# A change to a kernel

A Trainium2 kernel in raw Bass. Each change is traced through the code before it is run; then its result is given, and at the end why.

## The inputs

From the reference program:

~~~python
D_MODEL = 1024
BATCH = 1
SEQ = 256
DEPTH = 1
D_MIX = D_MODEL
D_POOL = D_MIX // 2
POOL_WINDOWS = (2, 4, 8, 16)
N_POOL_GROUPS = len(POOL_WINDOWS)
POOL_GROUP = D_POOL // N_POOL_GROUPS
D_ATTN = D_MIX - D_POOL
HEAD_DIM = 64
N_HEADS = D_ATTN // HEAD_DIM
DILATED_PATTERNS = ((128, 1), (512, 4), (2048, 16))
Q_BLOCK = 128
N_EXPERTS = 32
TOP_K = 4
D_EXPERT = D_MODEL
SWIGLU_LIMIT = 7.0
SWIGLU_ALPHA = 1.702
EPS = 1e-5
NEG_INF = -1e30
kernel_name = 'hybrid_pool_dilated_attn_moe'
_drawn_inputs = setup_inputs
def setup_inputs(seed: int = 0) -> dict:
    key = jax.random.key(seed)
    ks = jax.random.split(key, 14)
    f32 = jnp.float32
    d_in = D_POOL + 3 * D_ATTN
    nrm = lambda k, shape, scale: jax.random.normal(k, shape, f32) * scale
    return {
        'x': nrm(ks[0], (BATCH, SEQ, D_MODEL), 1.0),
        'g_mix': 1.0 + nrm(ks[1], (DEPTH, D_MODEL), 0.02),
        'w_in': nrm(ks[2], (DEPTH, D_MODEL, d_in), D_MODEL ** -0.5),
        'w_pool': nrm(ks[3], (DEPTH, N_POOL_GROUPS, POOL_GROUP, POOL_GROUP), POOL_GROUP ** -0.5),
        'pool_scale': 1.0 + nrm(ks[4], (DEPTH, D_POOL), 0.02),
        'w_out': nrm(ks[5], (DEPTH, D_MIX, D_MODEL), D_MIX ** -0.5),
        'g_ffn': 1.0 + nrm(ks[6], (DEPTH, D_MODEL), 0.02),
        'w_router': nrm(ks[7], (DEPTH, D_MODEL, N_EXPERTS), D_MODEL ** -0.5),
        'b_router': nrm(ks[8], (DEPTH, N_EXPERTS), 0.01),
        'w_gu': nrm(ks[9], (DEPTH, N_EXPERTS, D_MODEL, 2 * D_EXPERT), D_MODEL ** -0.5),
        'b_gu': nrm(ks[10], (DEPTH, N_EXPERTS, 2 * D_EXPERT), 0.01),
        'w_down': nrm(ks[11], (DEPTH, N_EXPERTS, D_EXPERT, D_MODEL), D_EXPERT ** -0.5),
        'b_down': nrm(ks[12], (DEPTH, N_EXPERTS, D_MODEL), 0.01),
        'g_final': 1.0 + nrm(ks[13], (D_MODEL,), 0.02),
    }
def setup_inputs(seed=0):
    import zlib
    import numpy as np
    out = dict(_drawn_inputs(seed))
    spreads = {}
    factors = {'b_gu': 8.0, 'b_down': 8.0, 'g_final': 2.745}
    for name, (base, spread) in spreads.items():
        noise = np.random.default_rng([zlib.crc32(name.encode()), seed]).standard_normal(out[name].shape)
        drawn = base * np.exp(spread * noise) if base else spread * noise
        out[name] = __import__('jax').numpy.asarray(drawn.astype(out[name].dtype))
    for name, factor in factors.items():
        out[name] = (out[name] * factor).astype(out[name].dtype)
    return out
~~~

## The kernel

This version passes the check below. Parts that the changes do not touch are left out, as marked.

~~~python
from contextlib import ExitStack
import concourse.bass as bass
import numpy as np
from concourse import mybir
F32 = mybir.dt.float32
F32R = mybir.dt.float32r
I32 = mybir.dt.int32
U32 = mybir.dt.uint32
ALU = mybir.AluOpType
ACT = mybir.ActivationFunctionType
AX = mybir.AxisListType
P = 128
T, D = 256, 1024
TT = T // P
DC = D // P
DP = 512
DA = 512
H, HD = 8, 64
WINDOWS = (2, 4, 8, 16)
PATTERNS = ((128, 1), (512, 4), (2048, 16))
E, K, FE = 32, 4, 1024
LIMIT, ALPHA, EPS = 7.0, 1.702, 1e-5
NEG = -1e30
SLOTS = 64
PAD = 16
# ... lines 26 to 39 stand in the diff
def constants():
    c = np.zeros((P, N_CONST), np.float32)
    def put(name, a):
        lo, hi = _AT[name]
        c[:a.shape[0], lo:hi] = a
    r = np.arange(P)
# ... lines 46 to 59 stand in the diff
                 w_gu, b_gu, w_down, b_down, g_final, consts, out):
    KB = 1024
    with ExitStack() as ctx:
        def sem(name):
            return ctx.enter_context(nc.semaphore(name))
# ... lines 65 to 67 left out
        def at(name, shape, dt, off):
            size = 4
            for s in shape[1:]:
                size *= s
            assert off + size <= arena_bytes, (name, off, size)
# ... lines 73 to 127 stand in the diff
            for s in shape[1:]:
                size *= s
            top[0] += (size + 31) // 32 * 32
            return at(name, shape, dt, top[0] - (size + 31) // 32 * 32)
# ... lines 132 to 146 stand in the diff
        i8 = small("i8", [P, TT, 8], U32)
        i4 = small("i4", [P, TT, K])
        nv1 = small("nv1", [P, TT])
# ... lines 150 to 164 left out
        ps = ctx.enter_context(nc.psum_tensor("ps", [P, 8, 512], F32))
# ... lines 166 to 168 left out
        def c_(name, rows=P):
            lo, hi = _AT[name]
            return cst[0:rows, lo:hi]
        def bc(ap, *dims):
            return ap.broadcast_to(list(dims))
# ... lines 174 to 180 stand in the diff
        out_weighted, out_ready = sem("out_weighted"), [sem(f"out_ready{t}") for t in range(TT)]
        stored = sem("stored")
        squares, inv_ready, rstd_ready, scaled = sem("squares"), sem("inv_ready"), sem("rstd_ready"), sem("scaled")
# ... lines 184 to 202 stand in the diff
            sem("top_ready"), sem("exp4_done"), sem("mask_ready"), sem("ranked"), sem("comb_ready"),
            sem("comb_turned"))
        rounds_ready, ysc_zeroed, dispT_zeroed, comb2_zeroed = (
            sem("rounds_ready"), sem("ysc_zeroed"), sem("dispT_zeroed"), sem("comb2_zeroed"))
        unit_used = sem("unit_used")
        bias_turned, biasT_ready, bias_added = sem("bias_turned"), sem("biasT_ready"), sem("bias_added")
        gu_copied, outputs_ready = sem("gu_copied"), sem("outputs_ready")
        gu_turned, gate_clipped, up_clipped = sem("gu_turned"), sem("gate_clipped"), sem("up_clipped")
        sig_done, gsig_done, act_ready = sem("sig_done"), sem("gsig_done"), sem("act_ready")
        disp_ready, gated_ready, gathered, xT_ready = (
            sem("disp_ready"), sem("gated_ready"), sem("gathered"), sem("xT_ready"))
        pair_copied, disp_turned, dispT_ready = sem("pair_copied"), sem("disp_turned"), sem("dispT_ready")
        scattered, added, pair_taken = sem("scattered"), sem("added"), sem("pair_taken")
# ... lines 216 to 220 left out
        def buffer(half, k):
            return (half * ITER_U + PRE_U + k) % RAW
# ... lines 223 to 239 stand in the diff
                else:
                    u = first - GU_U
# ... lines 242 to 265 stand in the diff
            def iteration(j, half, last):
                i = j * 2 + half
                a = pair_of(i) * 2
                nxt = pair_of(i + 1) * 2
                for k in range(EARLY, ITER_U + (0 if last else EARLY)):
# ... lines 271 to 273 left out
                    sp.wait_ge(unit_used, i * ITER_U + PRE_U + at_ - RAW + 1)
# ... lines 275 to 293 left out
        def _(pool):
            steps = [0]
            def link(ins):
                steps[0] += 1
                ins.then_inc(pool_step, 1)
                pool.wait_ge(pool_step, steps[0])
# ... lines 300 to 314 left out
            pool.tensor_tensor(mixT[:, 4:8, :], mixT[:, 4:8, :], uT[:, :, PAD:W], ALU.subtract).then_inc(pooled_ready, 1)
            pool.wait_ge(attended, 2)
            pool.memset(ysc[:, 0, :], 0.0).then_inc(ysc_zeroed, 1)
# ... lines 318 to 324 stand in the diff
            pool.wait_ge(gfin_loaded, 16)
            pool.wait_ge(added, last_pair * 4 + 6 + TT)
            pool.tensor_tensor(outs[:, 0, :], acc[:, 0, :], gfin[:], ALU.mult).then_inc(out_weighted, 1)
        @block.scalar
        def _(act):
# ... lines 330 to 386 stand in the diff
            def turned_scaled(t):
                act.wait_ge(h2_turned, 2 * t + 1)
                for c in range(4):
                    ins = act.activation(h2T[:, c, t * P:(t + 1) * P], ps[:, 4 + 2 * t, c * P:(c + 1) * P], ACT.Copy,
                                         scale=vecT[:, DC + 4 + c:DC + 5 + c])
                ins.then_inc(h2T_act, 1)
            def root(t):
                act.wait_ge(inv_ready, t + 2)
                act.activation(rs[:, t:t + 1], inv[:, t:t + 1], ACT.Sqrt).then_inc(rstd_ready, 1)
            sum_squares(0)
            turned_scaled(0)
            root(0)
# ... lines 399 to 409 stand in the diff
                               ps[:, M[job], :], ACT.Copy).then_inc(xT_ready, 1)
            def gu_copy(e, half, used):
# ... lines 412 to 414 left out
                act.activation(gu[:], ps[:, GU[half]:GU[half] + 2, :].rearrange("p a b -> p (a b)"),
                               ACT.Copy).then_inc(gu_copied, 1)
# ... lines 417 to 431 left out
            def iteration(i, last):
# ... lines 433 to 438 left out
                if not last:
                    gu_copy(i * 2 + 2, 0, used(i, 10))
# ... lines 441 to 447 stand in the diff
                iteration(i, False)
            iteration(last_pair, True)
            for t in range(TT):
                act.wait_ge(added, last_pair * 4 + 6 + TT + 2 * t)
                act.activation(junk3[t][:], acc[:, t, :], ACT.Square, accum_out=ssq[:, t:t + 1]).then_inc(squares, 1)
            for t in range(TT):
                act.wait_ge(inv_ready, 4 + t)
                act.activation(rs[:, t:t + 1], inv[:, t:t + 1], ACT.Sqrt).then_inc(rstd_ready, 1)
            act.wait_ge(rstd_ready, 4)
            act.wait_ge(out_weighted, 1)
            act.activation(outs[:, 0, :], outs[:, 0, :], ACT.Copy, scale=rs[:, 0:1]).then_inc(out_ready[0], 1)
        @block.vector
        def _(dve):
            steps = [0]
            def link(ins):
# ... lines 463 to 518 stand in the diff
                                ps[:, 4 + n % 4, :]).then_inc(prT_dve, 1)
# ... lines 520 to 546 left out
            def normalise(t):
                dve.wait_ge(rstd_ready, t + 2)
                dve.scalar_tensor_tensor(out=h2[:, t, :], in0=acc[:, t, :], scalar=rs[:, t:t + 1], in1=gffn[:],
                                         op0=ALU.mult, op1=ALU.mult).then_inc(scaled, 1)
            def top(t):
                dve.wait_ge(logits, t + 1)
                link(dve.scalar_tensor_tensor(out=lg[:, t, :], in0=ps[:, t, 0:E], scalar=rs[:, t:t + 1],
                                              in1=brt[:], op0=ALU.mult, op1=ALU.add))
                link(dve.max(v8[:, t, :], lg[:, t, :]))
                link(dve.max_index(i8[:, t, :], v8[:, t, :], lg[:, t, :]))
            add_mixer(0, 0, 2, 1).then_inc(added, 1)
# ... lines 558 to 563 stand in the diff
            add_mixer(1, 1, 2, 3).then_inc(added, 1)
# ... lines 565 to 569 left out
            dve.tensor_scalar(nv1[:], v8[:, :, 0], -1.0, None, ALU.mult).then_inc(top_ready, 1)
# ... lines 571 to 616 left out
            link(dve.tensor_scalar(over[:], c_("limits"), most[:, 0:1], None, ALU.is_lt))
# ... lines 618 to 677 left out
            dve.wait_ge(rstd_ready, 5)
            dve.tensor_scalar(outs[:, 1, :], outs[:, 1, :], rs[:, 1:2], None, ALU.mult).then_inc(out_ready[1], 1)
        @block.tensor
        def _(pe):
            def mm(out_, lhsT, rhs, start=True, stop=True, shared=False):
                return pe.matmul(out_, lhsT, rhs, start=start, stop=stop, skip_group_check=shared)
# ... lines 684 to 741 stand in the diff
                    rows = slice((h % 2) * HD, (h % 2 + 1) * HD)
                    per = 512 // keys
# ... lines 744 to 778 stand in the diff
                    out_ = ps[:, bank + h // 4, (h % 4) * (HD + 1):(h % 4 + 1) * (HD + 1)]
                    for kb in range(tile + 1):
# ... lines 781 to 802 stand in the diff
            project(0, 1, range(4, DC)).then_inc(projected, 1)
            project(1, 0, range(4, DC)).then_inc(projected, 1)
# ... lines 805 to 828 left out
            for m in range(DC):
                for h in range(2):
                    col = 2 * m + h
                    src = bgu[:, h * FE:(h + 1) * FE].rearrange("e (u q r) -> e u r q", q=P, r=4)[:, m // 4, m % 4, :]
# ... lines 833 to 850 left out
            def gu_unit(half, c, s, value):
# ... lines 852 to 854 left out
                for b in range(2):
# ... lines 856 to 862 stand in the diff
                pe.wait_ge(raw_loaded[s], value)
                for r in range(4):
                    m = 4 * u + r
# ... lines 866 to 872 stand in the diff
                for m in range(DC):
                    ins = pe.transpose(ps[:, M[m // 4], (m % 4) * P:(m % 4 + 1) * P],
                                       gu[:].rearrange("p (u q r) -> p u r q", q=P, r=4)[:, m // 4, m % 4, :], c_("ident"))
                ins.then_inc(gu_turned, 1)
            def scatter(t):
                for h in range(2):
                    rows = slice(h * SLOTS, (h + 1) * SLOTS)
                    for a in range(2):
# ... lines 881 to 887 stand in the diff
                pe.wait_ge(xT_ready, c // 4 + 1)
# ... lines 889 to 973 left out
~~~

## The check

Each version is built for the chip and then run in the instruction-level simulator with its race detector on. The run must end, and the outputs must be finite and agree with the reference within bounds. A version can fail by a data race, a semaphore race, a deadlock, NaN or inf, wrong values, a read of memory that it has not written, or a refusal by the build. The simulator fills memory that was never written with NaN and refuses most reads of bytes that still belong to an earlier tile.

## Change 1, to the kernel above

~~~diff
--- before.py
+++ after.py
@@ -26,14 +26,16 @@
 N_IN = DP + 3 * DA
 UW = 2048
 RAW = 8
+PLACE = (4, 5, 2, 3, 6, 7, 0, 1)
+HALF = N_IN // 2
 GU_U, DN_U = 4, 2
 EARLY = RAW - GU_U
 ITER_U = 2 * (GU_U + DN_U)
 PRE_U = GU_U
 PAIRS = E // 2
 _AT, _n = {}, 0
-for _name, _w in (("ident", P), ("earlier", P), ("ones", P), ("stack", SLOTS), ("slots", SLOTS), ("experts", E),
-                  ("limits", 4), ("count0", P), ("count1", 2 * P), ("invcount", 4 * PAD)):
+for _name, _w in (("ident", P), ("earlier", P), ("ones", P), ("slots", SLOTS), ("experts", E),
+                  ("limits", 4), ("lncount0", P), ("lncount1", 2 * P), ("invcount", 4 * PAD)):
     _AT[_name] = (_n, _n + _w)
     _n += _w
 N_CONST = _n
@@ -46,14 +48,14 @@
     put("ident", np.eye(P))
     put("earlier", r[:, None] < r[None, :])
     put("ones", np.ones((P, P)))
-    put("stack", np.concatenate([np.eye(SLOTS)] * 2))
     put("slots", np.tile(np.arange(SLOTS), (P, 1)))
     put("experts", np.tile(np.arange(E), (P, 1)))
     put("limits", np.tile([SLOTS, 2 * SLOTS, 3 * SLOTS, T], (P, 1)))
     diff = np.arange(T)[:, None] - np.arange(T)[None, :]
     seen = sum(((diff >= 0) & (diff % d == 0) & (diff // d <= w // d)).astype(np.float32) for w, d in PATTERNS)
-    put("count0", seen[:P, :P])
-    put("count1", seen[P:])
+    lncount = np.where(seen > 0, np.log(np.maximum(seen, 1)), NEG)
+    put("lncount0", lncount[:P, :P])
+    put("lncount1", lncount[P:])
     put("invcount", np.tile(np.concatenate([1.0 / np.minimum(np.arange(PAD) + 1.0, w) for w in WINDOWS]), (P, 1)))
     return c
 def hybrid_layer(nc, x, g_mix, w_in, w_pool, pool_scale, w_out, g_ffn, w_router, b_router,
@@ -73,55 +75,51 @@
             return nc.alloc_sbuf_tensor_at(name, shape, dt, offset=base + off)
         W = PAD + T
         raw = at("raw", [P, RAW, 2, UW], F32, 0)
-        acc = at("acc", [P, TT, D], F32, 144 * KB)
-        h2 = at("h2", [P, TT, D], F32, 152 * KB)
-        xT = at("xT", [P, DC, 2, SLOTS], F32, 160 * KB)
-        gu = at("gu", [P, FE], F32, 164 * KB)
-        gate = at("gate", [P, DC, SLOTS], F32, 168 * KB)
-        lin = at("lin", [P, DC, SLOTS], F32, 170 * KB)
-        sig = at("sig", [P, DC, SLOTS], F32, 172 * KB)
-        actT = at("actT", [P, 2, DC, SLOTS], F32, 176 * KB)
-        biased = at("biased", [P, DC, 2, SLOTS], F32, 180 * KB)
-        ysc = at("ysc", [P, 2, 512], F32, 184 * KB)
-        disp = at("disp", [P, TT, 2, SLOTS], F32, 189 * KB)
-        gated = at("gated", [P, TT, 2, 2, SLOTS], F32, 190 * KB)
-        dispT = at("dispT", [P, 2, TT, P], F32, 192 * KB)
-        comb2 = at("comb2", [P, TT, P], F32, 194 * KB)
-        biasT = at("biasT", [P, 2 * DC, E], F32, 195 * KB)
+        acc = at("acc", [P, TT, D], F32, 160 * KB)
+        xT = at("xT", [P, DC, 2, SLOTS], F32, 136 * KB)
+        gu = at("gu", [P, FE], F32, 140 * KB)
+        gate = at("gate", [P, DC, SLOTS], F32, 144 * KB)
+        lin = at("lin", [P, DC, SLOTS], F32, 146 * KB)
+        sig = at("sig", [P, DC, SLOTS], F32, 148 * KB)
+        actT = at("actT", [P, 2, DC, SLOTS], F32, 150 * KB)
+        biased = at("biased", [P, DC, 2, SLOTS], F32, 154 * KB)
+        dispT = at("dispT", [P, 2, TT, P], F32, 158 * KB)
+        ysc = at("ysc", [P, 2, 512], F32, 176 * KB)
+        biasT = at("biasT", [P, 2 * DC, E], F32, 180 * KB)
+        comb2 = at("comb2", [P, TT, P], F32, 182 * KB)
+        h2 = at("h2", [P, TT, D], F32, 184 * KB)
+        disp = at("disp", [P, TT, 2, SLOTS], F32, 192 * KB + 256)
+        gated = at("gated", [P, TT, 2, 2, SLOTS], F32, 193 * KB + 256)
         gfin = at("gfin", [P, D], F32, 128 * KB)
-        outs = at("outs", [P, TT, D], F32, 132 * KB)
-        junk3 = [at(f"junk3{t}", [P, D], F32, (152 + 4 * t) * KB) for t in range(TT)]
-        win = at("win", [P, DC, N_IN], F32, 0)
-        wsp = [at(f"wsp{n}", [P, 2, UW], F32R, off * KB) for n, off in enumerate((64, 80))]
-        hTh = at("hTh", [P, DC, T], F32R, 96 * KB)
-        hTl = at("hTl", [P, DC, T], F32R, 104 * KB)
-        wout = at("wout", [P, DC, D], F32, 112 * KB)
-        qT = at("qT", [P, 4, T], F32, 64 * KB)
-        kT = at("kT", [P, 4, T], F32, 68 * KB)
-        xr = at("xr", [P, TT, D], F32, 152 * KB)
-        sm1 = at("sm1", [P, H, 2 * P], F32, 152 * KB)
-        junk2 = [at(f"junk2{t}", [P, D], F32, (152 + 4 * t) * KB) for t in range(TT)]
-        junk = [at(f"junk{t}", [P, D], F32, (160 + 4 * t) * KB) for t in range(TT)]
-        pr1 = at("pr1", [P, H, 2 * P], F32, 160 * KB)
-        h2T = at("h2T", [P, DC, T], F32, 160 * KB)
-        sm0 = at("sm0", [P, H, P], F32, 168 * KB)
-        yat = at("yat", [P, TT, DA], F32, 168 * KB)
-        onehot = at("onehot", [P, TT, K, E], F32, 168 * KB)
-        weighted = at("weighted", [P, TT, K, E], F32, 169 * KB)
-        wpool = at("wpool", [P, 4, P], F32, 172 * KB)
-        neg0 = at("neg0", [P, P], F32, 174 * KB)
-        neg1 = at("neg1", [P, 2 * P], F32, 174 * KB + 512)
-        vecs = at("vecs", [2 * DC + 4, P], F32, 175 * KB + 512)
-        pr0 = at("pr0", [P, H, P], F32, 172 * KB)
-        gffn = at("gffn", [P, D], F32, 172 * KB)
-        uT = at("uT", [P, 4, W], F32, 176 * KB)
-        wsA = at("wsA", [P, 4, W], F32, 176 * KB + 16 * W)
-        wsB = at("wsB", [P, 4, W], F32, 176 * KB + 32 * W)
-        assert 48 * W <= 13 * KB
-        prT = at("prT", [P, 3 * H, P], F32, 176 * KB)
-        bgu = at("bgu", [E, 2 * FE], F32, 176 * KB)
-        mixT = at("mixT", [P, DC, T], F32, 189 * KB)
+        outs = at("outs", [P, TT, D], F32, 168 * KB)
+        junk3 = [at(f"junk3{t}", [P, D], F32, (184 + 4 * t) * KB) for t in range(TT)]
+        win = at("win", [P, 2, DC, HALF], F32, 0)
+        winl = at("winl", [P, 2, DC, HALF], F32R, 0)
+        winh = at("winh", [P, 2, DC, HALF], F32R, 64 * KB)
+        wout = at("wout", [P, DC, D], F32, 128 * KB)
+        hTh = at("hTh", [P, DC, T], F32R, 168 * KB)
+        hTl = at("hTl", [P, DC, T], F32R, 176 * KB)
+        junk = [at(f"junk{t}", [P, D], F32, (128 + 4 * t) * KB) for t in range(TT)]
+        diag = at("diag", [P, TT, P], F32, 136 * KB)
+        vecs = at("vecs", [2 * DC + 4, P], F32, 137 * KB)
+        mixT = at("mixT", [P, DC, T], F32, 0)
+        wsA = at("wsA", [P, 4, W], F32, 8 * KB)
+        wsB = at("wsB", [P, 4, W], F32, 8 * KB + 16 * W)
+        sm1 = at("sm1", [P, H, 2 * P], F32, 16 * KB + 512)
+        yat = at("yat", [P, TT, DA], F32, 16 * KB + 512)
+        sm0 = at("sm0", [P, H, P], F32, 24 * KB + 512)
+        wpool = at("wpool", [P, 4, P], F32, 28 * KB + 512)
+        uT = at("uT", [P, 4, W], F32, 184 * KB)
+        qT = at("qT", [P, 4, T], F32, 188 * KB + 256)
+        kT = at("kT", [P, 4, T], F32, 192 * KB + 256)
+        gffn = at("gffn", [P, D], F32, 192 * KB + 256)
         vau = at("vau", [P, TT, H, HD + 1], F32, 197 * KB)
+        prT = at("prT", [P, 3 * H, P], F32, 168 * KB)
+        bgu = at("bgu", [E, 2 * FE], F32, 168 * KB)
+        junk2 = [at(f"junk2{t}", [P, D], F32, (184 + 4 * t) * KB) for t in range(TT)]
+        h2T = at("h2T", [P, DC, T], F32, 128 * KB)
+        onehot = at("onehot", [P, TT, K, E], F32, 154 * KB)
+        weighted = at("weighted", [P, TT, K, E], F32, 155 * KB)
         top = [0]
         def small(name, shape, dt=F32):
             size = 4
@@ -132,15 +130,17 @@
         top[0] = 197 * KB + 4 * TT * H * (HD + 1)
         cst = small("cst", [P, N_CONST])
         wrt = small("wrt", [P, DC, E])
+        rsb = small("rsb", [P, T])
         brt = small("brt", [P, E])
         vecT = small("vecT", [P, 2 * DC + 4])
         ssq = small("ssq", [P, TT])
         inv = small("inv", [P, TT])
         rs = small("rs", [P, TT])
+        rsq = small("rsq", [P, TT])
         mxs = small("mxs", [P, 2, H])
         nmx = small("nmx", [P, 2, H])
         rden = small("rden", [P, 2, H])
-        scrap = small("scrap", [P, 1])
+        scrap = small("scrap", [P, 8])
         top[0] = 197 * KB
         lg = small("lg", [P, TT, E])
         v8 = small("v8", [P, TT, 8])
@@ -174,7 +174,8 @@
         x_loaded = [sem(f"x_loaded{t}") for t in range(TT)]
         raw_loaded = [sem(f"raw_loaded{s}") for s in range(RAW)]
         win_loaded = [sem(f"win_loaded{c}") for c in range(DC)]
-        const_loaded, vec_loaded, wout_loaded = sem("const_loaded"), sem("vec_loaded"), sem("wout_loaded")
+        ident_loaded, const_loaded, vec_loaded, wout_loaded = (
+            sem("ident_loaded"), sem("const_loaded"), sem("vec_loaded"), sem("wout_loaded"))
         wpool_loaded, router_loaded = sem("wpool_loaded"), sem("router_loaded")
         bgu_loaded, bdown_loaded = sem("bgu_loaded"), sem("bdown_loaded")
         gffn_loaded, gfin_loaded = sem("gffn_loaded"), sem("gfin_loaded")
@@ -184,19 +185,20 @@
         dve_step, pool_step = sem("dve_step"), sem("pool_step")
         vec_turned, vec_ready = sem("vec_turned"), sem("vec_ready")
         x_turned, hTh_ready, hTl_ready = sem("x_turned"), sem("hTh_ready"), sem("hTl_ready")
-        win_high, win_low, ymix_dve = sem("win_high"), sem("win_low"), sem("ymix_dve")
-        u_summed, qk_summed = sem("u_summed"), sem("qk_summed")
+        win_high, win_low, ymix_dve = (
+            [sem(f"win_high{h}") for h in range(2)], [sem(f"win_low{h}") for h in range(2)], sem("ymix_dve"))
+        diag_ready, rsb_turned, rsb_ready = sem("diag_ready"), sem("rsb_turned"), sem("rsb_ready")
+        q_summed, u_summed, k_summed = sem("q_summed"), sem("u_summed"), sem("k_summed")
         win_used, q_ready, k_ready, u_ready, v_ready = (
             sem("win_used"), sem("q_ready"), sem("k_ready"), sem("u_ready"), sem("v_ready"))
         windows_summed, means_ready = sem("windows_summed"), sem("means_ready")
         pads_ready, pooled_ready, ypool_done, ypool_ready = (
             sem("pads_ready"), sem("pooled_ready"), sem("ypool_done"), sem("ypool_ready"))
-        scores, masked, max_ready, exp_done, probs = (
-            sem("scores"), sem("masked"), sem("max_ready"), sem("exp_done"), sem("probs"))
+        scores, masked, max_ready, exp_done = sem("scores"), sem("masked"), sem("max_ready"), sem("exp_done")
         probs_turned, prT_act, prT_dve, attended, yat_ready, yat_turned, ymix_ready = (
             sem("probs_turned"), sem("prT_act"), sem("prT_dve"), sem("attended"), sem("yat_ready"),
             sem("yat_turned"), sem("ymix_ready"))
-        half_projected, half_added = sem("half_projected"), sem("half_added")
+        half_added = sem("half_added")
         projected, h2_turned, h2T_act, h2T_dve, logits = (
             sem("projected"), sem("h2_turned"), sem("h2T_act"), sem("h2T_dve"), sem("logits"))
         top_ready, exp4_done, mask_ready, ranked, comb_ready, comb_turned = (
@@ -223,17 +225,21 @@
         block = ctx.enter_context(nc.Block())
         @block.sync
         def _(sp):
+            sp.dma_start(cst[:, 0:P], consts[:, 0:P]).then_inc(ident_loaded, 16)
             for t in range(TT):
                 sp.dma_start(acc[:, t, :], x[0, t * P:(t + 1) * P, :]).then_inc(x_loaded[t], 16)
-            sp.dma_start(cst[:], consts).then_inc(const_loaded, 16)
             for c in range(DC):
-                sp.dma_start(win[:, c, :], w_in[0, c * P:(c + 1) * P, :]).then_inc(win_loaded[c], 16)
-            sp.dma_start(wpool[:], w_pool[0].rearrange("g c d -> c g d")).then_inc(wpool_loaded, 16)
-            sp.dma_start(wout[:], w_out[0].rearrange("(c p) n -> p c n", p=P)).then_inc(wout_loaded, 16)
+                sp.dma_start(win[:, :, c, :], w_in[0, c * P:(c + 1) * P, :].rearrange("p (h n) -> p h n", h=2)).then_inc(
+                    win_loaded[c], 16)
+                if c == 1:
+                    sp.dma_start(cst[:, P:N_CONST], consts[:, P:N_CONST]).then_inc(const_loaded, 16)
             sp.dma_start(wrt[:], w_router[0].rearrange("(c p) e -> p c e", p=P)).then_inc(router_loaded, 16)
             sp.dma_start(brt[:], b_router.broadcast_to([P, E])).then_inc(router_loaded, 16)
+            sp.wait_ge(rsb_turned, 1)
+            sp.wait_ge(squares, 2)
+            sp.dma_start(wout[:], w_out[0].rearrange("(c p) n -> p c n", p=P)).then_inc(wout_loaded, 16)
             def load(e, first, s):
-                dst = raw[:, s].rearrange("p r n -> p (r n)")
+                dst = raw[:, PLACE[s]].rearrange("p r n -> p (r n)")
                 if first < GU_U:
                     src = w_gu[0, bass.ds(e, 1), 2 * first * P:2 * (first + 1) * P, :].rearrange(
                         "a (p r) n -> p (a r n)", r=2)
@@ -242,24 +248,26 @@
                     src = w_down[0, bass.ds(e, 1), 4 * u * P:4 * (u + 1) * P, :].rearrange(
                         "a (p r) n -> p (a r n)", r=4)
                 sp.dma_start(dst, src).then_inc(raw_loaded[s], 16)
-            for c in range(PRE_U):
-                sp.wait_ge(win_low, 2 * c + 2)
-                load(0, c, c)
-            sp.wait_ge(win_used, DC)
+            sp.wait_ge(u_summed, 1)
+            load(0, 0, 0)
+            load(0, 1, 1)
+            sp.dma_start(wpool[:], w_pool[0].rearrange("g c d -> c g d")).then_inc(wpool_loaded, 16)
+            sp.wait_ge(win_used, 1)
+            load(0, 2, 2)
+            load(0, 3, 3)
+            load(1, 0, 4)
             load(1, 1, 5)
-            load(1, 2, 6)
             sp.wait_ge(scores, 2)
-            load(1, 0, 4)
-            sp.wait_ge(probs_turned, 6)
             sp.dma_start(gffn[:], g_ffn.broadcast_to([P, D])).then_inc(gffn_loaded, 16)
-            sp.wait_ge(half_projected, 1)
-            load(1, 3, 7)
             sp.wait_ge(attended, 2)
             sp.dma_start(bgu[:], b_gu[0]).then_inc(bgu_loaded, 16)
             sp.wait_ge(ysc_zeroed, 1)
             for h in range(2):
                 sp.dma_start(ysc[h * SLOTS:h * SLOTS + E, 0, :], b_down[0, :, h * 512:(h + 1) * 512]).then_inc(bdown_loaded, 16)
             sp.wait_ge(projected, 3)
+            load(1, 2, 6)
+            load(1, 3, 7)
+            sp.wait_ge(logits, 2)
             sp.dma_start(gfin[:], g_final.rearrange("(a n) -> a n", a=1).broadcast_to([P, D])).then_inc(gfin_loaded, 16)
             sp.wait_ge(rounds_ready, 1)
             last_two = sp.snap(sp.value_load(further[0:1, 0:1], min_val=0, max_val=T // SLOTS - 1) * (PAIRS // 2) + (PAIRS // 2 - 1))
@@ -318,7 +326,7 @@
             pool.wait_ge(projected, 3)
             pool.memset(comb2[:], 0.0).then_inc(comb2_zeroed, 1)
             pool.memset(dispT[:, 1, :, :], 0.0).then_inc(dispT_zeroed, 1)
-            pool.wait_ge(scaled, 2 * TT)
+            pool.wait_ge(scaled, TT)
             pool.memset(ysc[:, 1, :], 0.0).then_inc(ysc_zeroed, 1)
             pool.wait_ge(rounds_ready, 1)
             last_pair = pool.snap(pool.value_load(further[0:1, 0:1], min_val=0, max_val=T // SLOTS - 1) * PAIRS + (PAIRS - 1))
@@ -330,57 +338,68 @@
             act.dma_start(vecs[0:DC, :], g_mix.rearrange("a (c p) -> (a c) p", p=P)).then_inc(vec_loaded, 16)
             act.dma_start(vecs[DC:DC + 4, :], pool_scale.rearrange("a (c p) -> (a c) p", p=P)).then_inc(vec_loaded, 16)
             act.dma_start(vecs[DC + 4:2 * DC + 4, :], g_ffn.rearrange("a (c p) -> (a c) p", p=P)).then_inc(vec_loaded, 16)
-            act.wait_ge(const_loaded, 16)
-            act.activation(scrap[:], c_("ones")[:, 0:1], ACT.Sqrt)
-            for t in range(TT):
-                act.wait_ge(x_loaded[t], 16)
-            for t in range(TT):
-                act.activation(junk[t][:], acc[:, t, :], ACT.Square, accum_out=ssq[:, t:t + 1]).then_inc(squares, 1)
-            act.wait_ge(inv_ready, 1)
-            act.activation(rs[:], inv[:], ACT.Sqrt).then_inc(rstd_ready, 1)
-            def win_part(c):
-                act.wait_ge(win_loaded[c], 16)
-                if c >= 2:
-                    act.wait_ge(win_used, c - 1)
-                act.activation(wsp[c % 2][:, 0, :], win[:, c, :], ACT.Copy).then_inc(win_high, 1)
-            win_part(0)
-            act.wait_ge(vec_ready, 1)
-            for b in range(4):
+            act.wait_ge(ident_loaded, 16)
+            act.activation(scrap[:, 0:1], c_("ident")[:, 0:1], ACT.Sqrt)
+            def win_part(h, c):
+                if h == 0:
+                    act.wait_ge(win_loaded[c], 16)
+                act.activation(winh[:, h, c, :], win[:, h, c, :], ACT.Copy).then_inc(win_high[h], 1)
+            def turned_high(b):
                 act.wait_ge(x_turned, b + 1)
                 for c in (2 * b, 2 * b + 1):
                     ins = act.activation(hTh[:, c, :], ps[:, b, (c % 2) * T:(c % 2 + 1) * T], ACT.Copy,
                                          scale=vecT[:, c:c + 1])
                 ins.then_inc(hTh_ready, 1)
-            for c in range(1, DC):
-                win_part(c)
-            act.wait_ge(u_summed, 1)
-            act.activation(uT[:, :, PAD:W], ps[:, 4:6, :].rearrange("p a (b t) -> p (a b) t", b=2),
-                           ACT.Copy).then_inc(u_ready, 1)
-            act.wait_ge(qk_summed, 1)
-            act.activation(qT[:].rearrange("p c t -> p (c t)"), ps[:, 0:2, :].rearrange("p a b -> p (a b)"),
+            act.wait_ge(vec_ready, 1)
+            turned_high(0)
+            win_part(0, 0)
+            turned_high(1)
+            turned_high(2)
+            turned_high(3)
+            win_part(0, 1)
+            for t in range(TT):
+                act.wait_ge(x_loaded[t], 16)
+                act.activation(junk[t][:], acc[:, t, :], ACT.Square, accum_out=ssq[:, t:t + 1]).then_inc(squares, 1)
+            win_part(1, 0)
+            win_part(0, 2)
+            act.wait_ge(inv_ready, 1)
+            act.activation(rs[:], inv[:], ACT.Sqrt).then_inc(rstd_ready, 1)
+            win_part(1, 1)
+            for c in range(3, DC):
+                win_part(0, c)
+                win_part(1, c - 1)
+            win_part(1, DC - 1)
+            act.activation(scrap[:, 1:2], c_("ident")[:, 0:1], ACT.Exp)
+            act.wait_ge(q_summed, 1)
+            act.activation(qT[:].rearrange("p c t -> p (c t)"), ps[:, 6:8, :].rearrange("p a b -> p (a b)"),
                            ACT.Copy).then_inc(q_ready, 1)
-            def exps(tile, pr, sm):
+            def exps(tile, sm):
                 act.wait_ge(max_ready, tile + 1)
                 for s in range(H):
-                    ins = act.activation(pr[:, s, :], sm[:, s, :], ACT.Exp, bias=nmx[:, tile, s:s + 1])
+                    ins = act.activation(sm[:, s, :], sm[:, s, :], ACT.Exp, bias=nmx[:, tile, s:s + 1])
                 ins.then_inc(exp_done, 1)
             act.wait_ge(windows_summed, 1)
             for g, w in enumerate(WINDOWS):
                 ins = act.activation(mixT[:, 4 + g, PAD:T], (wsA, wsB)[g % 2][:, g, 2 * PAD:W], ACT.Copy, scale=1.0 / w)
             ins.then_inc(means_ready, 1)
-            exps(0, pr1, sm1)
-            act.wait_ge(ypool_done, 1)
-            for g in range(4):
-                ins = act.activation(mixT[:, g, :], ps[:, 6 + g // 2, (g % 2) * T:(g % 2 + 1) * T], ACT.Copy,
-                                     scale=vecT[:, DC + g:DC + g + 1])
-            ins.then_inc(ypool_ready, 1)
-            exps(1, pr0, sm0)
+            exps(0, sm1)
+            exps(1, sm0)
+            act.wait_ge(win_used, 1)
+            act.activation(vau[:, 1, :, 0:HD], ps[:, 3, :].rearrange("p (h d) -> p h d", h=H), ACT.Copy,
+                           scale=rs[:, 1:2]).then_inc(v_ready, 1)
             for n in (0, 2, 4):
                 act.wait_ge(probs_turned, n + 1)
                 act.activation(prT[:, 4 * n:4 * n + 4, :].rearrange("p a b -> p (a b)"), ps[:, 4 + n % 4, :],
                                ACT.Copy).then_inc(prT_act, 1)
+                if n == 2:
+                    act.wait_ge(ypool_done, 1)
+                    for g in range(4):
+                        ins = act.activation(mixT[:, g, :], ps[:, g // 2, (g % 2) * T:(g % 2 + 1) * T], ACT.Copy,
+                                             scale=vecT[:, DC + g:DC + g + 1])
+                    ins.then_inc(ypool_ready, 1)
             act.wait_ge(yat_turned, 1)
             act.activation(mixT[:, 4:6, :].rearrange("p a b -> p (a b)"), ps[:, 6, :], ACT.Copy).then_inc(ymix_ready, 1)
+            act.activation(scrap[:, 2:3], c_("ident")[:, 0:1], ACT.Sqrt)
             def sum_squares(t):
                 act.wait_ge(added, 1 + t)
                 act.activation(junk2[t][:], acc[:, t, :], ACT.Square, accum_out=ssq[:, t:t + 1]).then_inc(squares, 1)
@@ -399,11 +418,12 @@
             turned_scaled(1)
             sum_squares(1)
             root(1)
-            act.activation(scrap[:], c_("ones")[:, 0:1], ACT.Exp)
+            act.activation(scrap[:, 3:4], c_("ones")[:, 0:1], ACT.Exp)
             act.wait_ge(top_ready, 1)
             for t in range(TT):
                 act.activation(e4[:, t, :], v8[:, t, 0:K], ACT.Exp, bias=nv1[:, t:t + 1],
                                accum_out=s4[:, t:t + 1]).then_inc(exp4_done, 1)
+            act.activation(scrap[:, 4:5], c_("ident")[:, 0:1], ACT.Sigmoid)
             def gather_copy(job, count):
                 act.wait_ge(gathered, count)
                 act.activation(xT[:, 4 * job:4 * job + 4].rearrange("p c e s -> p (c e s)"),
@@ -441,7 +461,7 @@
                     sigmoid(i * 2 + 2)
                     y_copy(i, 1, used(i, 12))
                 else:
-                    act.activation(scrap[:], c_("ones")[:, 0:1], ACT.Sqrt)
+                    act.activation(scrap[:, 5:6], c_("ones")[:, 0:1], ACT.Sqrt)
                     act.wait_ge(unit_used, used(i, ITER_U - GU_U))
                     act.activation(ysc[0:SLOTS, 1, :], ps[0:SLOTS, Y[1], :], ACT.Copy).then_inc(outputs_ready, 1)
             with act.Fori(0, last_pair) as i:
@@ -463,56 +483,67 @@
                 steps[0] += 1
                 ins.then_inc(dve_step, 1)
                 dve.wait_ge(dve_step, steps[0])
-            dve.wait_ge(const_loaded, 16)
-            dve.tensor_scalar(neg0[:], c_("count0"), 0.0, NEG, ALU.is_equal, ALU.mult)
-            link(dve.tensor_scalar(neg1[:], c_("count1"), 0.0, NEG, ALU.is_equal, ALU.mult))
-            dve.wait_ge(squares, 2)
-            link(dve.tensor_scalar(inv[:], ssq[:], 1.0 / D, EPS, ALU.mult, ALU.add))
-            dve.reciprocal(inv[:], inv[:]).then_inc(inv_ready, 1)
-            dve.wait_ge(rstd_ready, 1)
-            for t in range(TT):
-                dve.tensor_scalar(xr[:, t, :], acc[:, t, :], rs[:, t:t + 1], None, ALU.mult).then_inc(scaled, 1)
             dve.wait_ge(vec_turned, 1)
             dve.tensor_copy(vecT[:], ps[:, 7, 0:2 * DC + 4]).then_inc(vec_ready, 1)
             dve.wait_ge(vec_ready, 1)
-            def win_rest(c):
-                dve.wait_ge(win_high, c + 1)
-                dve.tensor_tensor(wsp[c % 2][:, 1, :], win[:, c, :], wsp[c % 2][:, 0, :].bitcast(F32),
-                                  ALU.subtract).then_inc(win_low, 1)
-            win_rest(0)
-            for b in range(4):
+            def win_rest(h, c):
+                dve.wait_ge(win_high[h], c + 1)
+                dve.tensor_tensor(winl[:, h, c, :], win[:, h, c, :], winh[:, h, c, :].bitcast(F32),
+                                  ALU.subtract).then_inc(win_low[h], 1)
+            def turned_low(b):
                 dve.wait_ge(hTh_ready, b + 1)
                 for c in (2 * b, 2 * b + 1):
                     ins = dve.scalar_tensor_tensor(
                         out=hTl[:, c, :], in0=ps[:, b, (c % 2) * T:(c % 2 + 1) * T], scalar=vecT[:, c:c + 1],
                         in1=hTh[:, c, :].bitcast(F32), op0=ALU.mult, op1=ALU.subtract)
                 ins.then_inc(hTl_ready, 1)
-            for c in range(1, DC):
-                win_rest(c)
-            dve.wait_ge(qk_summed, 1)
-            dve.tensor_copy(kT[:].rearrange("p c t -> p (c t)"),
-                            ps[:, 2:4, :].rearrange("p a b -> p (a b)")).then_inc(k_ready, 1)
-            dve.wait_ge(win_used, DC)
+            turned_low(0)
+            win_rest(0, 0)
+            turned_low(1)
+            turned_low(2)
+            turned_low(3)
+            win_rest(0, 1)
+            dve.wait_ge(squares, 2)
+            link(dve.tensor_scalar(inv[:], ssq[:], 1.0 / D, EPS, ALU.mult, ALU.add))
+            dve.reciprocal(inv[:], inv[:]).then_inc(inv_ready, 1)
+            win_rest(1, 0)
+            win_rest(0, 2)
+            dve.wait_ge(rstd_ready, 1)
+            dve.tensor_scalar(rsq[:], rs[:], HD ** -0.5, None, ALU.mult)
             for t in range(TT):
-                ins = dve.tensor_copy(vau[:, t, :, 0:HD], ps[:, 6 + t, :].rearrange("p (h d) -> p h d", h=H))
-            ins.then_inc(v_ready, 1)
-            def mask_and_max(n, sm, bank, neg, keys):
+                ins = dve.tensor_scalar(diag[:, t, :], c_("ident"), rs[:, t:t + 1], None, ALU.mult)
+            ins.then_inc(diag_ready, 1)
+            win_rest(1, 1)
+            for c in range(3, DC):
+                win_rest(0, c)
+                if c == 5:
+                    dve.wait_ge(rsb_turned, 1)
+                    dve.tensor_copy(rsb[:], ps[:, 2, 0:T]).then_inc(rsb_ready, 1)
+                win_rest(1, c - 1)
+            win_rest(1, DC - 1)
+            def by_rstd(out_, bank):
+                return dve.tensor_tensor(out_, ps[:, bank:bank + 2, :].rearrange("p a (b t) -> p (a b) t", b=2),
+                                         bc(rsb[:].rearrange("p (a t) -> p a t", a=1), P, 4, T), ALU.mult)
+            dve.wait_ge(rsb_ready, 1)
+            dve.wait_ge(u_summed, 1)
+            by_rstd(uT[:, :, PAD:W], 4).then_inc(u_ready, 1)
+            dve.wait_ge(k_summed, 1)
+            by_rstd(kT[:], 0).then_inc(k_ready, 1)
+            def mask_and_max(n, sm, bank, lncount, keys):
                 dve.wait_ge(scores, n + 1)
                 dve.scalar_tensor_tensor(
                     out=sm[:], in0=ps[:, bank:bank + H * keys // 512, :].rearrange("p a (b k) -> p (a b) k", k=keys),
-                    scalar=HD ** -0.5, in1=bc(neg[:].rearrange("p (a k) -> p a k", a=1), P, H, keys),
+                    scalar=rsq[:, 1 - n:2 - n], in1=bc(c_(lncount).rearrange("p (a k) -> p a k", a=1), P, H, keys),
                     op0=ALU.mult, op1=ALU.add).then_inc(masked, 1)
                 dve.wait_ge(masked, n + 1)
                 link(dve.tensor_reduce(mxs[:, n, :], sm[:], AX.X, ALU.max))
                 dve.tensor_scalar(nmx[:, n, :], mxs[:, n, :], -1.0, None, ALU.mult).then_inc(max_ready, 1)
-            def times_count(n, pr, count, keys):
-                dve.wait_ge(exp_done, n + 1)
-                dve.tensor_tensor(pr[:], pr[:], bc(c_(count).rearrange("p (a k) -> p a k", a=1), P, H, keys),
-                                  ALU.mult).then_inc(probs, 1)
-            mask_and_max(0, sm1, 0, neg1, 2 * P)
-            mask_and_max(1, sm0, 4, neg0, P)
-            times_count(0, pr1, "count1", 2 * P)
-            times_count(1, pr0, "count0", P)
+            dve.wait_ge(const_loaded, 16)
+            mask_and_max(0, sm1, 4, "lncount1", 2 * P)
+            mask_and_max(1, sm0, 0, "lncount0", P)
+            dve.wait_ge(win_used, 1)
+            dve.tensor_scalar(vau[:, 0, :, 0:HD], ps[:, 2, :].rearrange("p (h d) -> p h d", h=H), rs[:, 0:1], None,
+                              ALU.mult).then_inc(v_ready, 1)
             for n in (1, 3, 5):
                 dve.wait_ge(probs_turned, n + 1)
                 dve.tensor_copy(prT[:, 4 * n:4 * n + 4, :].rearrange("p a b -> p (a b)"),
@@ -558,6 +589,7 @@
             add_mixer(1, 0, 1, 2).then_inc(half_added, 1)
             dve.wait_ge(gffn_loaded, 16)
             dve.wait_ge(router_loaded, 32)
+            dve.wait_ge(const_loaded, 16)
             turned_scaled(0)
             inverse_tile(0, 2)
             normalise(0)
@@ -684,58 +716,55 @@
             def stay_awake(n, bank=3):
                 for _ in range(n):
                     mm(ps[:, bank, :], c_("ident"), cst[:, 0:512])
-            pe.wait_ge(const_loaded, 16)
-            stay_awake(2)
+            pe.wait_ge(ident_loaded, 16)
+            for _ in range(8):
+                mm(ps[:, 4, 0:P], c_("ident"), c_("ident"))
             pe.wait_ge(vec_loaded, 48)
             pe.transpose(ps[:, 7, 0:2 * DC + 4], vecs[:], c_("ident", 2 * DC + 4)[:, 0:2 * DC + 4]).then_inc(vec_turned, 1)
-            def turn(src, done):
-                for c in range(DC):
-                    for t in range(TT):
-                        ins = pe.transpose(ps[:, c // 2, (c % 2) * T + t * P:(c % 2) * T + (t + 1) * P],
-                                           src[:, t, c * P:(c + 1) * P], c_("ident"))
-                    if c % 2:
-                        ins.then_inc(done, 1)
-            pe.wait_ge(scaled, 2)
-            turn(xr, x_turned)
-            def by_channel(c, bank, column):
-                wh, wl = wsp[c % 2][:, 0, :], wsp[c % 2][:, 1, :]
+            for t in range(TT):
+                pe.wait_ge(x_loaded[t], 16)
+            for c in range(DC):
+                for t in range(TT):
+                    ins = pe.transpose(ps[:, c // 2, (c % 2) * T + t * P:(c % 2) * T + (t + 1) * P],
+                                       acc[:, t, c * P:(c + 1) * P], c_("ident"))
+                if c % 2:
+                    ins.then_inc(x_turned, 1)
+            def by_channel(c, bank, h, column):
                 first, last = c == 0, c == DC - 1
                 for j in range(4):
                     o = ps[:, bank + j // 2, (j % 2) * T:(j % 2 + 1) * T]
                     cols = slice(column + j * P, column + (j + 1) * P)
-                    mm(o, wh[:, cols], hTh[:, c, :], start=first and j % 2 == 0, stop=False, shared=True)
-                    mm(o, wh[:, cols], hTl[:, c, :], start=False, stop=False, shared=True)
-                    ins = mm(o, wl[:, cols], hTh[:, c, :], start=False, stop=last, shared=True)
+                    mm(o, winh[:, h, c, cols], hTh[:, c, :], start=first and j % 2 == 0, stop=False, shared=True)
+                    mm(o, winh[:, h, c, cols], hTl[:, c, :], start=False, stop=False, shared=True)
+                    ins = mm(o, winl[:, h, c, cols], hTh[:, c, :], start=False, stop=last, shared=True)
                 return ins
-            def by_token(c):
-                wh, wl = wsp[c % 2][:, 0, :], wsp[c % 2][:, 1, :]
+            def by_token(c, h, column):
                 first, last = c == 0, c == DC - 1
                 for t in range(TT):
-                    o, cols, tok = ps[:, 6 + t, :], slice(DP + 2 * DA, N_IN), slice(t * P, (t + 1) * P)
-                    mm(o, hTh[:, c, tok], wh[:, cols], start=first, stop=False)
-                    mm(o, hTh[:, c, tok], wl[:, cols], start=False, stop=False)
-                    ins = mm(o, hTl[:, c, tok], wh[:, cols], start=False, stop=last)
+                    o, cols, tok = ps[:, 2 + t, :], slice(column, column + DA), slice(t * P, (t + 1) * P)
+                    mm(o, hTh[:, c, tok], winh[:, h, c, cols], start=first, stop=False)
+                    mm(o, hTh[:, c, tok], winl[:, h, c, cols], start=False, stop=False)
+                    ins = mm(o, hTl[:, c, tok], winh[:, h, c, cols], start=False, stop=last)
                 return ins
+            pe.wait_ge(vec_ready, 1)
             for c in range(DC):
-                if c < 2:
-                    pe.wait_ge(hTl_ready, 1)
-                pe.wait_ge(win_low, c + 1)
-                u = by_channel(c, 4, 0)
-                if c == 0:
-                    pe.wait_ge(vec_ready, 1)
-                    by_token(c)
-                    pe.wait_ge(hTl_ready, 4)
-                by_channel(c, 0, DP)
-                qk = by_channel(c, 2, DP + DA)
-                if c == DC - 1:
-                    u.then_inc(u_summed, 1)
-                    qk.then_inc(qk_summed, 1)
-                (by_token(c) if c else qk).then_inc(win_used, 1)
-            pe.wait_ge(q_ready, 1)
-            pe.wait_ge(k_ready, 1)
-            for n, (bank, keys) in enumerate(((0, 2 * P), (4, P))):
-                if n == 1:
-                    pe.wait_ge(u_ready, 1)
+                pe.wait_ge(hTl_ready, c // 2 + 1)
+                pe.wait_ge(win_low[0], c + 1)
+                q = by_channel(c, 6, 0, DP)
+                u = by_channel(c, 4, 0, 0)
+                if c == 2:
+                    pe.wait_ge(const_loaded, 16)
+                    pe.wait_ge(diag_ready, 1)
+                    for t in range(TT):
+                        ins = mm(ps[:, 2, t * P:(t + 1) * P], c_("ones"), diag[:, t, :])
+                    ins.then_inc(rsb_turned, 1)
+            q.then_inc(q_summed, 1)
+            u.then_inc(u_summed, 1)
+            for c in range(DC):
+                pe.wait_ge(win_low[1], c + 1)
+                k = by_channel(c, 0, 1, 0)
+            k.then_inc(k_summed, 1)
+            def score(n, bank, keys):
                 tile = 1 - n
                 for h in range(H):
                     s = (h % 2) * 4 + h // 2
@@ -744,35 +773,40 @@
                     ins = mm(ps[:, bank + s // per, (s % per) * keys:(s % per + 1) * keys],
                              qT[rows, h // 2, tile * P:(tile + 1) * P], kT[rows, h // 2, 0:keys])
                 ins.then_inc(scores, 1)
-            pe.wait_ge(pooled_ready, 1)
-            pe.wait_ge(wpool_loaded, 16)
-            pe.wait_ge(v_ready, 1)
-            for g in range(4):
-                ins = mm(ps[:, 6 + g // 2, (g % 2) * T:(g % 2 + 1) * T], wpool[:, g, :], mixT[:, 4 + g, :])
-            ins.then_inc(ypool_done, 1)
+            pe.wait_ge(rsb_ready, 1)
+            for c in range(DC):
+                if c == 2:
+                    pe.wait_ge(q_ready, 1)
+                    pe.wait_ge(u_ready, 1)
+                    pe.wait_ge(k_ready, 1)
+                    score(0, 4, 2 * P)
+                    score(1, 0, P)
+                v = by_token(c, 1, DA)
+            v.then_inc(win_used, 1)
             def project(t, n, chunks):
                 for c in chunks:
                     ins = mm(ps[:, 2 * t + n, :], mixT[:, c, t * P:(t + 1) * P],
                              wout[:, c, n * 512:(n + 1) * 512], start=c == 0, stop=c == DC - 1)
                 return ins
-            pe.wait_ge(ypool_ready, 1)
-            pe.wait_ge(wout_loaded, 16)
-            pe.wait_ge(masked, 1)
-            project(0, 0, range(4))
-            project(0, 1, range(4))
-            pe.wait_ge(probs, 1)
-            pe.wait_ge(masked, 2)
-            for n in range(6):
-                if n == 4:
-                    project(1, 0, range(2))
-                    pe.wait_ge(probs, 2)
-                    pe.wait_ge(prT_act, 1)
-                if n == 5:
-                    pe.wait_ge(prT_dve, 1)
+            def turn_probs(n):
                 for j in range(4):
-                    src = pr0[:, 4 * (n - 4) + j, :] if n >= 4 else pr1[:, 2 * n + j // 2, (j % 2) * P:(j % 2 + 1) * P]
+                    src = sm0[:, 4 * (n - 4) + j, :] if n >= 4 else sm1[:, 2 * n + j // 2, (j % 2) * P:(j % 2 + 1) * P]
                     ins = pe.transpose(ps[:, 4 + n % 4, j * P:(j + 1) * P], src, c_("ident"))
                 ins.then_inc(probs_turned, 1)
+            pe.wait_ge(exp_done, 1)
+            for n in range(4):
+                turn_probs(n)
+            pe.wait_ge(pooled_ready, 1)
+            pe.wait_ge(wpool_loaded, 16)
+            pe.wait_ge(masked, 2)
+            for g in range(4):
+                ins = mm(ps[:, g // 2, (g % 2) * T:(g % 2 + 1) * T], wpool[:, g, :], mixT[:, 4 + g, :])
+            ins.then_inc(ypool_done, 1)
+            pe.wait_ge(exp_done, 2)
+            pe.wait_ge(prT_act, 1)
+            turn_probs(4)
+            pe.wait_ge(prT_dve, 1)
+            turn_probs(5)
             def attend(tile, bank):
                 for h in range(H):
                     s = (h % 2) * 4 + h // 2
@@ -781,22 +815,26 @@
                         src = 2 * s + kb if tile else 2 * H + s
                         ins = mm(out_, prT[:, src, :], vau[:, kb, h, :], start=kb == 0, stop=kb == tile)
                 ins.then_inc(attended, 1)
-            project(1, 0, range(2, 4))
             pe.wait_ge(prT_act, 2)
             pe.wait_ge(prT_dve, 2)
             pe.wait_ge(pads_ready, 2)
+            pe.wait_ge(v_ready, 2)
             attend(1, 6)
             pe.wait_ge(prT_act, 3)
             pe.wait_ge(prT_dve, 3)
             attend(0, 4)
-            project(1, 1, range(2))
+            pe.wait_ge(ypool_ready, 1)
+            pe.wait_ge(wout_loaded, 16)
+            project(0, 0, range(4))
+            project(0, 1, range(4))
             pe.wait_ge(yat_ready, 2)
             for j in range(4):
                 for t in range(TT):
                     ins = pe.transpose(ps[:, 6 + j // 2, (j % 2) * T + t * P:(j % 2) * T + (t + 1) * P],
                                        yat[:, t, j * P:(j + 1) * P], c_("ident"))
             ins.then_inc(yat_turned, 1)
-            project(1, 1, range(2, 4)).then_inc(half_projected, 1)
+            project(1, 0, range(4))
+            project(1, 1, range(4))
             pe.wait_ge(ymix_ready, 1)
             pe.wait_ge(ymix_dve, 1)
             project(0, 0, range(4, DC))
@@ -856,7 +894,7 @@
                     for h in range(2):
                         col = h * FE + b * 512
                         ins = mm(ps[h * SLOTS:(h + 1) * SLOTS, GU[half] + b, :], xT[:, c, half, :],
-                                 raw[:, s, r, col:col + 512], start=c == 0, stop=c == DC - 1)
+                                 raw[:, PLACE[s], r, col:col + 512], start=c == 0, stop=c == DC - 1)
                 if r == 1:
                     ins.then_inc(unit_used, 1)
             def down_unit(half, u, s, value):
@@ -866,7 +904,7 @@
                     for h in range(2):
                         col = r % 2 * D + h * 512
                         ins = mm(ps[h * SLOTS:(h + 1) * SLOTS, Y[half], :], actT[:, half, m, :],
-                                 raw[:, s, r // 2, col:col + 512], start=m == 0, stop=m == DC - 1)
+                                 raw[:, PLACE[s], r // 2, col:col + 512], start=m == 0, stop=m == DC - 1)
                 ins.then_inc(unit_used, 1)
             def turn_gu(e):
                 pe.wait_ge(gu_copied, e + 1)
@@ -881,7 +919,7 @@
                         ins = mm(ps[:, M[h], :], dispT[rows, a, t, :], ysc[rows, a, :], start=a == 0, stop=a == 1)
                     ins.then_inc(scattered, 1)
             pe.wait_ge(disp_ready, 1)
-            pe.wait_ge(scaled, 2 * TT)
+            pe.wait_ge(scaled, TT)
             gather(0)
             gather(1)
             for c in range(DC):
~~~

### Trace

1. Inventory, in diff order.
- Constants: `PLACE`, `HALF` = 1024. "stack" goes; count tables become `lncount0/1`.
- SBUF: nearly every offset changes. `winl` aliases `win` (0-64 KB); `winh` is at 64-128, `wout` at 128-160.
- Smalls: adds `rsb`, `rsq`, and a wider `scrap`.
- Semaphores: `win_high`/`win_low` become lists. `diag_ready`, `rsb_*`, `q_summed` and `k_summed` are new; `probs` and `half_projected` go.
- Sync: constants split in two DMAs, loads regated.
- Pool and PE: `scaled` waits drop to `TT`.
- ACT/DVE/PE: rstd is applied after projection; banks are reassigned.

2. Does the smalls region fit? It starts at 201728 + 4160 = 205888. `cst` has 384+64+32+4+128+256+64 = 932 columns, 3728 bytes, padded to 3744: 209632. `wrt` gives 210656, `rsb` 211680, `brt` 211808, `vecT` (96) 211904. Four 32-byte tiles reach 212032, three 64-byte tiles 212224, `scrap` 212256. The Trainium skill gives about 208 KiB usable, 212992 bytes. `arena_bytes` and `base` are left out, so 736 bytes less any base is the estimate. The sum does not show a refusal.

3. Weight split, first trips. ACT makes (0,0), (0,1), (1,0), (0,2), (1,1), then (0,3), (1,2) and so on up to (1,7). DVE's `win_rest` calls use the same order, so `win_high[h] >= c+1` names the right chunk. Does half 1 read `win` unloaded? Each `win_part(1, c)` follows `win_part(0, c)`, which waited for the DMA carrying both halves. `winl` overwrites `win` elementwise at equal addresses, after ACT's read signalled through `win_high`. It is a one-pass fp32 `tensor_tensor`, and the 2-port hazard does not apply because that op has no 2-port mode.

4. Is there a cycle through `diag_ready`? PE at c=2 needs `win_low[0]` 3, `const_loaded` and `diag_ready`. DVE reaches diag after `squares` 2, (1,0), (0,2) and `rstd_ready`. ACT supplies both squares, (1,0) and (0,2) before waiting for `inv_ready`, which DVE gives before (1,0). DVE's wait at c=5 for `rsb_turned` needs only PE's c=2 work. `const_loaded` comes from a DMA with no wait before it. The chain advances.

5. PSUM in this phase. Transposed x is in banks 0-3, vectors in bank 7, u in 4-5, q in 6-7. q overwrites bank 7 after `pe.wait_ge(vec_ready, 1)`. The rsb product goes to bank 2 at c=2, when PE has waited only for `hTl_ready` 2; is x in bank 2 still being read? `diag_ready` is incremented by DVE after `turned_low(3)`. VectorE is strict FIFO, and `turned_low(2)` had waited for ACT. That closes it. k takes banks 0-1 after `hTl_ready` 4; v takes banks 2-3 after `rsb_ready`. Bank 4's j=0 start clears the bank, j=1 overwrites clear bits, and the same holds for the other pairs.

6. Is the deferred scale correct? `ones.T @ diag` puts rs[t] on all partitions. u and k multiply by it along tokens, and v uses rs per token partition. q stays raw, and score rows for tile 1-n use `rsq[:, 1 - n:2 - n]`: n=0 takes column 1, n=1 column 0. Adding ln(count) before exp equals multiplying by count after it; every row has its diagonal, so the maximum is finite. `rsq` is a pointer scalar written without its own increment; the later `rsb_ready` increment and DVE's wait on it cover the read.

7. Scores go to banks 4-7 and 0-1. Between v's c=1 and c=2, PE waits for `q_ready`, `u_ready` and `k_ready`, which cover all six banks. The open v groups are in 2-3, so no start clears them. Heads of different row halves land in different banks: s 0-3 in banks 4-5 and s 4-7 in 6-7; for 128 keys, banks 0 and 1.

8. Probabilities. `exp_done` 1 follows `max_ready` 1, so banks 4-7 have been read. `turn_probs(4)` reuses bank 4 after `prT_act` 1 and `turn_probs(5)` bank 5 after `prT_dve` 1. ypool in banks 0-1 waits for `masked` 2. ACT reads ypool between n=2 and n=4, while PE issues ypool before `turn_probs(4)`; no cycle. `attend(1, 6)` needs sources 0-15, supplied by two copies from each engine, and `v_ready` 2 counts both vau tiles. Projections in 0-1 wait for `ypool_ready`; banks 2-3 are free by `v_ready`.

9. Bytes 0-128 KB. Slots 0,1 go to places 4,5 (64-96 KB, `winh` half 0), after `u_summed`; q precedes u on PE, whose matmuls complete in order. Slots 2,3 go to 32-64 (`winl` half 1), and slots 4,5 to 96-128, after `win_used` from the last v matmul. Slots 6,7 go to 0-32, holding mixT, wsA/wsB, sm1, sm0, wpool and yat. Does `projected` 3 cover every reader? `add_mixer(1, 1, 2, 3)` ties 3 to the last projection; `pooled_ready` and PE order cover the rest. wsB ends at 16896, exactly where sm1 starts. Both `raw` readers use `PLACE[s]`.

10. wout at 128-160 replaces junk (`squares` 2), diag and vecs (`rsb_turned`). Can h2T at 128-136 clobber wout while tile 1 is still projecting? It covers chunks 0 and 1 only, and all four `range(4)` projections precede the waits on ymix and any h2 transpose. gfin over h2T waits for `logits` 2.

11. 168-197 KB. prT over hTh/hTl waits for `win_used`. bgu (8 KB, 168-176) and the ysc memset wait for `attended` 2. gffn over kT waits for `scores` 2. junk2 over uT/qT follows `added`. h2 over junk2 follows `rstd_ready`. disp/gated over gffn and biased over onehot/weighted depend on left-out writers; nothing printed contradicts their order.

12. Removed xr scaling leaves only normalise incrementing `scaled`, so `TT` is reached. The Pool pad and window lines are left out; its `u_ready` wait now meets a DVE increment, and PE's constant wait precedes it.

13. The forecast is a pass. The riskiest access is h2T over wout, closed by the chunk order of step 10; the arena margin of step 2 and unseen lines remain the doubt.

Verdict before the run: it passes the check (chance of passing: 81 in 100).

### Result

The version passed the check. It also gave the right result on a Trainium2 chip.

## Why change 1 passed

A near version deadlocked:

~~~text
DeadlockException: Deadlock detected!
simulate(): machine quiescent with 47 timeline(s) still parked — deadlock:
  core 0 I-1763: parked on SemWait { wait: SyncWait { sync_type: semaphore, id: 135, ant_name: Some("scaled"), wait_mode: sem_ge_imm, wait_value: Some(4), wait_reg: None }, receive_overhead_ns: 29 }
  core 0 I-2614: parked on SemWait { wait: SyncWait { sync_type: semaphore, id: 192, ant_name: Some("unit_used"), wait_mode: sem_ge_reg, wait_value: None, wait_reg: Some("SP_tmp_190") }, receive_overhead_ns: 0 }
[cut]
~~~

From that version to this one:

~~~diff
--- before.py
+++ after.py
@@ -327,5 +327,5 @@
             pool.memset(comb2[:], 0.0).then_inc(comb2_zeroed, 1)
             pool.memset(dispT[:, 1, :, :], 0.0).then_inc(dispT_zeroed, 1)
-            pool.wait_ge(scaled, 2 * TT)
+            pool.wait_ge(scaled, TT)
             pool.memset(ysc[:, 1, :], 0.0).then_inc(ysc_zeroed, 1)
             pool.wait_ge(rounds_ready, 1)
@@ -920,5 +920,5 @@
                     ins.then_inc(scattered, 1)
             pe.wait_ge(disp_ready, 1)
-            pe.wait_ge(scaled, 2 * TT)
+            pe.wait_ge(scaled, TT)
             gather(0)
             gather(1)
~~~

It could most easily have broken at `scaled`. In the old kernel DVE raised it four times: twice in the `xr` loop, `dve.tensor_scalar(xr[:, t, :], ...).then_inc(scaled, 1)`, and twice in `normalise(t)`, so `2 * TT` = 4 meant "both tiles normalised". Change 1 deletes the `xr` loop. Only `normalise` still increments the semaphore, so it can end at 2. Pool and PE now wait for `TT` = 2, the same event under the new count.

The near version deleted the loop but kept `2 * TT` in both waits. Its message shows `scaled` with `wait_value: Some(4)`, a count no remaining increment can supply. Whether I-1763 is PE's or Pool's wait is not named. The SP-register wait on `unit_used` fits: PE stands before the expert units that increment it, so it likely never reaches them.

The rule comes from the code and the message: a `wait_ge` passes only if the increments left in the program reach its value. Deleted buffer work also deleted counts. The second `normalise` call is in left-out lines; the pass supports it.

The trace in hindsight. The forecast was right. Step 12 decided it: with `xr` gone only `normalise` increments `scaled`, and both waits ask for 2. It was brief and did not trace the old total, 2 + 2 = 4. Step 13 instead ranked h2T over `wout` as riskiest. 

Recounted: `cst` 932 columns, 3728 bytes; smalls end at 212256, 736 below 212992; `wsB` ends at 16896, where `sm1` starts.

Step 2 lacked `base` and `arena_bytes`; the build settles that doubt. Steps 9, 11 and 12 lean on left-out lines: the last `projected` increment, the `disp`/`gated` writers, the Pool window code and the second `normalise`. The passing run supports those orders in the simulator, and the chip gave the right result.

To carry over. When a change deletes instructions that carry `then_inc`, recount the final total of that semaphore and compare it with every remaining `wait_ge` on every engine, including waits far from the deleted block.
